# A change to a kernel

A Trainium2 kernel in raw Bass. Each change is traced through the code before it is run; then its result is given, and at the end why.

## The inputs

From the reference program:

~~~python
D_MODEL = 1024
BATCH = 1
SEQ = 256
DEPTH = 2
GRID_W = 64
CTX_LEN = 256
D_FF = 2816
CONV_WIDTH = 31
CONV_PAD = (CONV_WIDTH - 1) // 2
N_Q_HEADS = 16
N_KV_HEADS = 4
HEAD_DIM = 64
WINDOW = 128
BLOCK = 128
ROPE_BASE = 10000.0
NORM_EPS = 1e-6
N_MOD = 9
N_CONV_LAYERS = (DEPTH + 1) // 2
N_ATTN_LAYERS = DEPTH // 2
Q_DIM = N_Q_HEADS * HEAD_DIM
KV_DIM = N_KV_HEADS * HEAD_DIM
N_HEADS = D_MODEL // HEAD_DIM
MOBA_HEADS = N_HEADS // 2
DIL_HEADS = N_HEADS - MOBA_HEADS
MOBA_BLOCK = 256
MOBA_TOPK = 3
MOBA_QCHUNK = 16
DIL_PAIRS = ((128, 1), (512, 4), (2048, 16))
DIL_BLOCK = 128
NSA_HEADS = N_HEADS
NSA_GROUPS = 4
NSA_HPG = NSA_HEADS // NSA_GROUPS
NSA_CMP_LEN = 32
NSA_CMP_STRIDE = 16
NSA_CMP_HIDDEN = 2 * HEAD_DIM
NSA_SEL_BLOCK = 64
NSA_SEL_TOPN = 16
NSA_WINDOW = 512
NSA_WIN_BLOCK = 128
NSA_QCHUNK = 32
NSA_FORCE = 1.0e6
REL_BUCKETS = 32
REL_MAX_DIST = 2048
FFN_HIDDEN = -((-8 * D_MODEL) // (3 * 256)) * 256
PLE_DIM = 256
N_EVEN = (DEPTH + 1) // 2
def setup_inputs(seed=0):
    out = dict(first_inputs(seed))
    for name, value in second_inputs(seed + 1).items():
        if name != "x":
            out[name + "_2"] = value
    return out
def setup_inputs(seed=0):
    import zlib
    import numpy as np
    out = dict(_drawn_inputs(seed))
    spreads = {}
    factors = {'conv_pw1_b': 8.0,
     'conv_dw_b': 5.316,
     'conv_ln_b': 7.179,
     'conv_pw2_b': 4.038,
     'attn_sink': 8.0,
     'norm_mix_2': 8.0,
     'norm_ffn_2': 5.176,
     'norm_ple_2': 200.0,
     'qn_moba_2': 8.0,
     'kn_moba_2': 8.0,
     'qn_dil_2': 8.0,
     'kn_dil_2': 8.0,
     'qn_nsa_2': 8.0,
     'kn_cmp_2': 100.314,
     'kn_slc_2': 8.0,
     'kn_win_2': 8.0,
     'cmp_k_pos_2': 8.0,
     'cmp_k_b1_2': 64.0,
     'cmp_k_b2_2': 187.564,
     'cmp_v_pos_2': 24.371,
     'cmp_v_b1_2': 200.0,
     'cmp_v_b2_2': 64.0}
    for name, (base, spread) in spreads.items():
        noise = np.random.default_rng([zlib.crc32(name.encode()), seed]).standard_normal(out[name].shape)
        drawn = base * np.exp(spread * noise) if base else spread * noise
        out[name] = jnp.asarray(drawn.astype(out[name].dtype))
    for name, factor in factors.items():
        out[name] = (out[name] * factor).astype(out[name].dtype)
    return out
~~~

## The kernel

This version passes the check below. Parts that the changes do not touch are left out, as marked.

~~~python
from contextlib import ExitStack
import numpy as np
import concourse.bass as bass
from concourse import mybir
F32 = mybir.dt.float32
F32R = mybir.dt.float32r
ALU = mybir.AluOpType
ACT = mybir.ActivationFunctionType
AX = mybir.AxisListType
P = 128
D = 1024
DT = D // P
S = 256
# ... lines 14 to 16 left out
SLAB_K, SLAB_N = 8, 256
# ... lines 18 to 33 left out
def line_tables():
# ... lines 35 to 37 left out
    count = np.zeros(384)
# ... lines 39 to 81 left out
VCOL = {}
_at = 0
for _name, _n in VECTORS:
    VCOL[_name] = _at
# ... lines 86 to 88 left out
class Stage:
    def __init__(self, kind, slabs=0, T=S, mod=None, layer=0, ada=0, gate=None, how=None, gain=None, what=None):
        self.kind, self.slabs, self.T, self.mod, self.layer = kind, slabs, T, mod, layer
        self.ada, self.gate, self.how, self.gain, self.what = ada, gate, how, gain, what
def ffn_stages(layer, tokens, ada=0, mod=None):
    return [Stage("up", 22 + ada, T=tokens, ada=ada), Stage("down", 12, T=tokens, mod=mod)]
def make_plan():
    st = [Stage("start"), Stage("ada", 10)]
    both = 2 * S
    for layer in range(2):
# ... lines 99 to 107 left out
        if layer == 0:
            st += [Stage("pw1", 8, T=both), Stage("conv"), Stage("pw2", 4, T=both, mod=1),
                   Stage("mods", mod=2, layer=0, gate=False),
                   Stage("norm", T=both, how="mod", mod=2),
                   Stage("up", 44, T=both, ada=22), Stage("mods", mod=2, layer=0, gate=True),
                   Stage("down", 12, T=both, mod=2)]
        else:
            st += [Stage("qkv", 6), Stage("att", what="window"), Stage("wo", 4, T=S, mod=1),
                   Stage("norm", T=S, how="mod", mod=2)]
            st += ffn_stages(1, S, mod=2)
    st += [Stage("norm", T=S, how="final")]
    for layer in range(2):
        st += [Stage("norm", T=S, how="gain", gain=VCOL["norm_mix"] + DT * layer)]
        if layer == 0:
            st += [Stage("qknorm", 8, gain=VCOL["qk_gain_ab"]), Stage("vab", 4), Stage("att", what="ab")]
        else:
            st += [Stage("qknorm", 6, gain=VCOL["qk_gain_nsa"]), Stage("nsakv", 5), Stage("cmp", 2),
                   Stage("att", what="nsa")]
# ... lines 126 to 132 stand in the diff
def plan_with_counts():
    at = dict(up=0, rs=0, add=0, n=0, m=0, u=0, h=0, sq=0, sum=0, std=0, g=0, q=0, att=0, qk=0)
    plan = make_plan()
    made, before = 0, None
    for st in plan:
        st.made = made
        st.add0, st.up0, st.rs0 = at["add"], at["up"], at["rs"]
# ... lines 140 to 146 stand in the diff
            at["q"] += st.ada
        elif st.kind == "ada":
            at["q"] += st.slabs
        elif st.kind == "norm":
            st.items = 2 * DT if (st.how == "mod" and st.T == 2 * S) else DT
            st.shared = st.how == "gain"
            at["u"] += st.items // 2 if st.shared else st.items
            at["up"] += st.items // 2 if st.shared else 0
            at["rs"] += 1
            at["h"] += st.items if st.how != "final" else 0
            made = st.items
        elif st.kind == "conv":
# ... lines 159 to 161 left out
        elif st.kind == "att":
            at["att"] += 1
        elif st.kind == "qknorm":
# ... lines 165 to 167 left out
        if st.kind in ("down", "pw2", "wo"):
            at["sq"] += 4
            at["add"] += 4
        if st.kind in ("norm", "conv"):
            st.summed = st.kind == "norm" and before in ("down", "pw2", "wo")
# ... lines 173 to 179 stand in the diff
    return 16 * (n // 2 + 1)
def room(m):
    return 1 + m // 2
def freed(m):
    return 2 + m // 2
class Steps:
    def __init__(self, eng, sem):
        self.eng, self.sem, self.n, self.dyn = eng, sem, 0, 0
    def done(self, ins):
        ins.then_inc(self.sem, 1)
        self.n += 1
        self.eng.wait_ge(self.sem, self.n + self.dyn)
# ... lines 192 to 204 left out
def build(nc, slabs_d, x_d, vec_d, const_d, w2_d, tab_d, hot_d, rope_d, mask_d, p_d, out_d, stop_after=None):
# ... lines 206 to 208 left out
        end.kind = "end"
# ... lines 210 to 213 left out
    with ExitStack() as ctx:
        def sb(name, shape, dt=F32, where=ctx):
            return where.enter_context(nc.sbuf_tensor(name, shape, dt))
        def sem(name):
            return ctx.enter_context(nc.semaphore(name))
# ... lines 219 to 252 left out
        with ExitStack() as at:
# ... lines 254 to 258 left out
            sc = sb("sc", [P, 4, 512], F32, at)
# ... lines 260 to 277 left out
        with ExitStack() as cm:
            bhi = sb("bhi", [P, 2, 16, 64], F32R, cm)
            blo = sb("blo", [P, 2, 16, 64], F32R, cm)
        blk = sc[:, :, :].rearrange("p a (b c) -> p (a b) c", c=64).rearrange("p (k l) c -> p k l c", k=2)
        with ExitStack() as pl:
            pT_raw = sb("ptok", [P, 2, S], F32, pl)
            phi = sb("phi", [P, 2, S], F32R, pl)
            plo = sb("plo", [P, 2, S], F32R, pl)
            pp = sb("pp", [P, DT, S], F32, pl)
# ... lines 287 to 295 left out
        acc = ctx.enter_context(nc.psum_tensor("acc", [P, 2, 2, 512], F32))
# ... lines 297 to 304 left out
        half_used = sem("half_used")
        slab_used = sem("slab_used")
# ... lines 307 to 311 left out
        eps_ready = sem("eps_ready")
        line_pe = sem("line_pe")
# ... lines 314 to 320 stand in the diff
        sq_ready = sem("sq_ready")
        sq_added = sem("sq_added")
# ... lines 323 to 328 left out
        h_ready = sem("h_ready")
# ... lines 330 to 357 left out
        o_hi = sem("o_hi")
        o_lo = sem("o_lo")
# ... lines 360 to 369 stand in the diff
        def x_final(eng, st):
            m = st.m0
# ... lines 372 to 379 left out
        def place(st, k):
            return (k // 2, k % 2) if st.items == 2 * DT else (k, 0)
        def conv_out(j):
            e = j - PE_TILES[0]
            return acc[:, e // 2, e % 2, :]
# ... lines 385 to 411 left out
        def _(pool):
# ... lines 413 to 433 left out
            def norm_share(st):
                x_final(pool, st)
                pool.wait_ge(rs_ready, st.rs0 + 1)
                for k in range(1, st.items, 2):
                    if k >= 4:
                        pool.wait_ge(h_ready, st.h0 + k - 3)
                    nc.gpsimd.tensor_tensor(ub[:, k % 4, :], x[:, k, 0:S], rs[:, 0:S], ALU.mult).then_inc(u_pool, 1)
            def conv_share(st):
                pool.wait_ge(acc_free[(st.m0 + 1) % 2], freed(st.m0 + 1))
                n = len(POOL_TILES)
                done = 0
                for t in range(CONV_W):
                    for add in (False, True) if t else (False,):
                        for j in POOL_TILES:
# ... lines 448 to 450 left out
                            if t:
                                pool.wait_ge(conv_pool, done - n + 1)
# ... lines 453 to 464 left out
            for st in plan:
# ... lines 466 to 469 left out
                if st.kind == "down" and not skewed:
                    skewed = True
                    pool.dma_start(skew_d, bass.AP(lines_d.tensor, 0, [[0, P], [1, NH * 768]])).then_inc(skew_done, 16)
                if st.kind == "qkv":
# ... lines 474 to 477 left out
                if st.kind == "qknorm":
# ... lines 479 to 482 left out
                    pool.dma_start(bt[:, 0:8, :], bias_rows(range(0, 8), 0)).then_inc(bias_landed, 16)
                    pool.dma_start(bt[:, 8:16, :], bias_rows(range(8, 16), 1 if ab else 0)).then_inc(bias_landed, 16)
# ... lines 485 to 500 stand in the diff
            act.dma_start(vec[:, :], vec_d).then_inc(vec_landed, 16)
            act.dma_start(const[:, :], const_d).then_inc(const_landed, 16)
            act.dma_start(w2[:, :], w2_d).then_inc(const_landed, 16)
            def hi(n, i=0, per=0):
# ... lines 505 to 507 left out
                for cols, used, ready in ((FIRST, half_used, hi_half), (SECOND, slab_used, hi_ready)):
                    if n >= 2:
                        act.wait_ge(used, n - 1 + i * per)
                    nc.scalar.activation(whi[:, n % 2, cols], raw[:, n % 2, cols], ACT.Copy).then_inc(ready, 1)
            def start(st):
                act.wait_ge(vec_landed, 16)
                act.wait_ge(eps_ready, 2)
                step.done(nc.scalar.activation(cs[:, :, 0], vec[:, VCOL["c"]:VCOL["c"] + DT], ACT.Silu))
                step.done(nc.scalar.activation(cs[:, :, 1], vec[:, VCOL["c_ctx"]:VCOL["c_ctx"] + DT], ACT.Silu))
                nc.scalar.activation(c4[:, :, 0:2], cs[:, :, :], ACT.Copy).then_inc(c_ready, 1)
# ... lines 518 to 520 left out
            def ada_row(n, q, i, per):
                act.wait_ge(slab_used, n + 1 + i * per)
                if q >= 2:
                    act.wait_ge(row_turned, q - 1 + 2 * i)
                nc.scalar.activation(arow[:, q % 2, :], B[2 + q % 2][0:4, 0:SLAB_N], ACT.Copy).then_inc(row_ready, 1)
# ... lines 526 to 533 left out
            def up(st):
                both = st.ada // 2
                act.wait_ge(lines_done, 16)
                for first, count, per in ((0, both, 4), (both, 11 - both, 2)):
# ... lines 538 to 541 left out
                    with act.Fori(0, count) as i:
# ... lines 543 to 549 left out
                        act.wait_ge(slab_used, n + per // 2 + i * per)
# ... lines 551 to 558 left out
                        nc.scalar.activation(ghi[:, bass.ds(2 * first + 2 * i, 2), 0:st.T], prod[:, :, 0:st.T],
                                             ACT.Copy).then_inc(g_hi, 1)
# ... lines 561 to 572 left out
            def norm(st):
# ... lines 574 to 603 left out
            def pw1(st):
                with act.Fori(0, 4) as i:
                    act.wait_ge(slab_used, st.n0 + 1 + 2 * i)
                    act.wait_ge(acc_free[(st.m0 + 1) % 2], room(st.m0 + 1) + i)
# ... lines 608 to 610 left out
                    ins.then_inc(acc_free[st.m0 % 2], 1)
                    hi(st.n0 + 2, i, 2)
                    hi(st.n0 + 3, i, 2)
            def conv(st):
# ... lines 615 to 641 left out
                for c in range(DT):
                    act.wait_ge(u_ready, st.u0 + c + 1)
                    if c >= 2:
                        act.wait_ge(h_ready, st.h0 + c - 1)
                    step.done(nc.scalar.activation(sq[:, c % 2, :], v[:, c, :], ACT.Silu,
                                                   bias=vec[:, VCOL["ln_b"] + c:VCOL["ln_b"] + c + 1]))
                    nc.scalar.activation(hhi[:, c, :], sq[:, c % 2, :], ACT.Copy).then_inc(h_hi, 1)
            def qkv(st):
                for c in range(6):
                    n, m = st.n0 + c, st.m0 + c
                    act.wait_ge(slab_used, n + 1)
# ... lines 653 to 661 left out
            def qknorm(st):
                n, m = st.n0, st.m0
                with act.Fori(0, st.slabs // 2) as i:
                    for c in range(2):
                        act.wait_ge(slab_used, n + c + 1 + 2 * i)
# ... lines 667 to 675 left out
            def vab(st):
                with act.Fori(0, 2) as i:
                    for c in range(2):
                        m = st.m0 + c
                        act.wait_ge(slab_used, st.n0 + c + 1 + 2 * i)
                        nc.scalar.activation(
                            vt[:, :].rearrange("p (a b) -> p a b", a=2)[:, :, bass.ds(512 * i + 256 * c, S)],
                            acc[:, m % 2, :, 0:S], ACT.Copy).then_inc(acc_free[m % 2], 1)
                        hi(st.n0 + c + 2, i, 2)
            def nsakv(st):
                for c in range(5):
                    n, m = st.n0 + c, st.m0 + c
                    act.wait_ge(slab_used, n + 1)
                    a = acc[:, m % 2, :, 0:S]
                    if c < 2:
                        for half in range(2):
                            for src in range(2):
                                ins = nc.scalar.activation(
                                    craw[64 * half:64 * half + 64, c, 2 * src:2 * src + 2, 0:S - 16 * half],
                                    acc[64 * src:64 * src + 64, m % 2, :, 16 * half:S], ACT.Copy)
                    elif c < 4:
                        ins = nc.scalar.activation(
                            vt[:, 0:1024].rearrange("p (a b) -> p a b", a=2)[:, :, 256 * (c - 2):256 * (c - 1)],
                            a, ACT.Copy)
                    else:
                        ins = nc.scalar.activation(gates[:, :, :], a[:, :, 0:48], ACT.Sigmoid)
# ... lines 702 to 709 stand in the diff
                    hi(st.n0 + kv + 2)
                    nc.scalar.activation(hid[:, kv, :, :].rearrange("p a b -> p (a b)"), acc[:, m % 2, 0, 0:64],
                                         ACT.Gelu_apprx_tanh, bias=vec[:, VCOL["cmp_b1"] + kv:VCOL["cmp_b1"] + kv + 1])\
# ... lines 713 to 715 left out
                step.done(nc.scalar.activation(kf, B[1][:, 0:64], ACT.Identity,
                                               bias=vec[:, VCOL["cmp_k_b2"]:VCOL["cmp_k_b2"] + 1]))
                nc.scalar.activation(kcsq[:, :], kf, ACT.Square).then_inc(cmp_act, 1)
                act.wait_ge(cmp_pe, 3)
# ... lines 720 to 726 stand in the diff
                    nc.scalar.activation(PcT[:, g, :, :], B[1 + g % 2][:, 0:256], ACT.Copy).then_inc(cmp_act, 1)
            def copy_k(st):
                src = kraw if st.what == "window" else QK
                act.wait_ge(att_ready, st.att0 + 1)
                if st.what == "window":
                    for g in range(NKV):
                        ins = nc.scalar.activation(kd[0:64, 2 * g:2 * g + 2, :],
                                                   kraw[64 * (g % 2):64 * (g % 2) + 64, g // 2, :], ACT.Copy)
                else:
                    for j in range(8):
                        g = j % 4
                        ins = nc.scalar.activation(kd[0:64, j, :],
                                                   QK[64 * (g % 2):64 * (g % 2) + 64, 8 + 2 * (j // 4) + g // 2, :],
                                                   ACT.Copy)
                ins.then_inc(kd_act, 1)
            def att(st):
# ... lines 743 to 757 left out
                def copied(u):
# ... lines 759 to 761 left out
                    nc.scalar.activation(pT[:, u % 2, 0:keys], B[(3, 0)[u % 2]][:, 0:keys], ACT.Copy)\
                        .then_inc(pt_ready, 1)
                def out_hi(pair):
                    act.wait_ge(pv_done, 2 + A0 + 4 * pair + 4)
                    nc.scalar.activation(ohi[:, pair, :], acc[:, pair % 2, 0, 0:S], ACT.Copy).then_inc(o_hi, 1)
                exps(0)
                exps(1)
                for u in range(UNITS):
                    copied(u)
                    if u + 2 < UNITS:
                        exps(u + 2)
                    if u % 4 == 1 and u > 4:
# ... lines 774 to 787 stand in the diff
                for c in range(4):
                    n, m = st.n0 + c, st.m0 + c
                    act.wait_ge(slab_used, n + 1)
                    if c >= 2:
                        act.wait_ge(acc_free[m % 2], freed(m - 2))
                    nc.scalar.activation(gate_sb[:, :, (c % 2) * S:(c % 2 + 1) * S], acc[:, m % 2, :, 0:S],
                                         ACT.Sigmoid).then_inc(ple_gate, 1)
                    hi(n + 2)
            run = dict(start=start, ada=ada, up=up, down=residual, pw2=residual, wo=residual, norm=norm, pw1=pw1,
                       conv=conv, qkv=qkv, qknorm=qknorm, vab=vab, nsakv=nsakv, cmp=cmp_, att=att,
                       pleproj=pleproj, plegate=plegate)
            for st in plan:
                if st.kind in run:
                    run[st.kind](st)
        @block.vector
        def _(dve):
            step = Steps(dve, dve_step)
            def lo(n, i=0, per=0, halves=(0, 1)):
                if n >= NS:
                    return
                for half in halves:
                    cols, ready, low = ((FIRST, hi_half, lo_half), (SECOND, hi_ready, lo_ready))[half]
                    dve.wait_ge(ready, n + 1 + i * per)
                    nc.vector.tensor_tensor(wlo[:, n % 2, cols], raw[:, n % 2, cols],
                                            whi[:, n % 2, cols].bitcast(F32), ALU.subtract).then_inc(low, 1)
            def let_pool_load():
                nc.vector.memset(junk[:, :], 0.0).then_inc(pool_go, 1)
# ... lines 815 to 832 left out
            def mods(st):
# ... lines 834 to 851 left out
            def norm(st):
# ... lines 853 to 857 left out
                def scaled(k):
                    scaled_row(nc.vector, st, k).then_inc(u_ready, 1)
                def low(k):
                    c, s = place(st, k)
                    cols = slice(S * s, S * s + S)
                    dve.wait_ge(h_hi, st.h0 + k + 1)
                    if st.how == "mod":
                        ins = nc.vector.scalar_tensor_tensor(hlo[:, c, cols], ub[:, k % 4, :],
                                                             mB[:, st.mod, c, s:s + 1],
                                                             hhi[:, c, cols].bitcast(F32), ALU.add, ALU.subtract)
                    elif k % 2:
                        g = st.gain + c
                        ins = nc.vector.scalar_tensor_tensor(hlo[:, c, cols], ub[:, k % 4, :], vec[:, g:g + 1],
                                                             hhi[:, c, cols].bitcast(F32), ALU.mult, ALU.subtract)
                    else:
                        ins = nc.vector.tensor_tensor(hlo[:, c, cols], ub[:, k % 4, :],
                                                      hhi[:, c, cols].bitcast(F32), ALU.subtract)
                    ins.then_inc(h_ready, 1)
                if st.how == "final":
# ... lines 877 to 891 stand in the diff
                for first, count, per in ((0, both, 4), (both, 11 - both, 2)):
                    if not count:
                        continue
                    n = st.n0 + 4 * first
                    m = st.m0 + 2 * first
                    T = st.T
                    with dve.Fori(0, count) as i:
# ... lines 899 to 902 left out
                        dve.wait_ge(slab_used, n + per + i * per)
                        dve.wait_ge(g_lo, st.g0 + first + 1 + i)
                        nc.vector.tensor_tensor(prod[:, :, 0:T], gate_sb[:, :, 0:T], acc[:, (m + 1) % 2, :, 0:T],
# ... lines 906 to 909 left out
                        nc.vector.tensor_tensor(glo[:, tiles, 0:T], prod[:, :, 0:T],
                                                ghi[:, tiles, 0:T].bitcast(F32), ALU.subtract).then_inc(g_lo, 1)
            def residual(st):
# ... lines 913 to 925 left out
                with dve.Fori(0, 2) as i:
                    for c in range(2):
                        m = st.m0 + c
                        for kk in range(ks):
                            n = st.n0 + ks * c + kk
                            if kk == ks - 1:
                                dve.wait_ge(slab_used, n + 1 + i * (2 * ks))
# ... lines 933 to 950 left out
            def pw1(st):
# ... lines 952 to 954 left out
                with dve.Fori(0, 4) as i:
                    lo(st.n0 + 2, i, 2)
                    dve.wait_ge(acc_free[a], freed(st.m0) + i)
                    dve.wait_ge(slab_used, st.n0 + 2 + 2 * i)
# ... lines 959 to 966 left out
            def conv(st):
# ... lines 968 to 983 left out
                for c in range(DT):
                    nc.vector.tensor_tensor(v[:, c, :], v[:, c, :], rs[:, :], ALU.subtract).then_inc(d_ready, 1)
                dve.wait_ge(std_ready, st.std0 + 1)
                step.done(nc.vector.reciprocal(rs[:, :], rs[:, :]))
                def scaled(c):
                    g = VCOL["ln_g"] + c
                    nc.vector.scalar_tensor_tensor(v[:, c, :], v[:, c, :], vec[:, g:g + 1], rs[:, :],
                                                   ALU.mult, ALU.mult).then_inc(u_ready, 1)
                scaled(0)
                scaled(1)
                for c in range(DT):
                    dve.wait_ge(h_hi, st.h0 + c + 1)
                    nc.vector.tensor_tensor(hlo[:, c, :], sq[:, c % 2, :], hhi[:, c, :].bitcast(F32), ALU.subtract)\
                        .then_inc(h_ready, 1)
# ... lines 998 to 1014 left out
            def qknorm(st):
                let_pool_load()
                n = st.n0
                with dve.Fori(0, st.slabs // 2) as i:
# ... lines 1019 to 1021 left out
                    for c in range(2):
                        dve.wait_ge(std_ready, st.std0 + c + 1 + 2 * i)
                        step.done(nc.vector.reciprocal(prod[:, c, :], prod[:, c, :]))
                        tiles = QK[:, bass.ds(2 * c + 4 * i, 2), :]
                        nc.vector.scalar_tensor_tensor(
                            tiles, tiles, vec[:, bass.ds(st.gain + c + 2 * i, 1)],
                            prod[:, c, :].rearrange("p (a b) -> p a b", a=2), ALU.mult, ALU.mult)\
                            .then_inc(qk_done, 1)
                step.end(2, st.slabs // 2)
# ... lines 1031 to 1034 left out
            def nsakv(st):
                for c in range(5):
                    lo(st.n0 + c + 2)
# ... lines 1038 to 1044 stand in the diff
                    src = bass.AP(r.tensor, r.offset, base + [[1, 16], [S, NKV], [16, NCMP]])
                    pos = vec[:, VCOL["cmp_pos"] + 16 * kv:VCOL["cmp_pos"] + 16 * kv + 16]
# ... lines 1047 to 1058 stand in the diff
                                               ALU.mult, ALU.mult).then_inc(cmp_dve, 1)
                dve.wait_ge(cmp_pe, 2)
# ... lines 1061 to 1067 stand in the diff
                        dve.wait_ge(cmp_pe, 4 + 2 * q + par)
                        bank = B[(1, 2, 3, 0)[2 * q + par]]
                        step.done(nc.vector.tensor_tensor(
                            Pc[:, q, par:NH:2, 0:ncol], bank[:, 0:P].rearrange("p (a b) -> p a b", a=8)[:, :, 0:ncol],
                            bt[:, par:NH:2, at:S:16], ALU.add))
                    step.done(nc.vector.tensor_reduce(cst[:, 0, :], pc, AX.X, ALU.max))
# ... lines 1074 to 1080 stand in the diff
                    step.done(nc.vector.reciprocal(cst[:, 2, :], cst[:, 1, :]))
                    step.done(nc.vector.tensor_tensor(cst[:, 2, :], cst[:, 2, :], gates[:, q, 0:48:3], ALU.mult))
                    nc.vector.tensor_tensor(pc, pc, across(cst[:, 2, :], ncol, 2), ALU.mult).then_inc(cmp_dve, 1)
            def att(st):
# ... lines 1085 to 1122 left out
                def normalised(u):
# ... lines 1124 to 1134 left out
                    for s in range(w):
                        p = sc[:, b, keys * s:keys * s + keys]
                        ins = nc.vector.tensor_scalar(p, p, sp[:, 7 + s:8 + s], None, ALU.mult)
                    ins.then_inc(p_ready, 1)
                def out_lo(pair):
                    dve.wait_ge(o_hi, A0 // 4 + pair + 1)
                    nc.vector.tensor_tensor(olo[:, pair, :], acc[:, pair % 2, 0, 0:S],
                                            ohi[:, pair, :].bitcast(F32), ALU.subtract).then_inc(o_lo, 1)
                biased(0)
                biased(1)
                for u in range(UNITS):
                    normalised(u)
                    if u + 2 < UNITS:
                        biased(u + 2)
# ... lines 1149 to 1159 stand in the diff
                    m = st.m0 + c
                    dve.wait_ge(ple_gate, 4 * st.layer + c + 1)
                    t = ub[:, 2 * (c % 2):2 * (c % 2) + 2, :]
                    step.done(nc.vector.tensor_tensor(t, gate_sb[:, :, (c % 2) * S:(c % 2 + 1) * S],
                                                      pp[:, 2 * c:2 * c + 2, :], ALU.mult))
                    xx = x[:, 2 * c:2 * c + 2, 0:S]
                    nc.vector.tensor_tensor(xx, xx, t, ALU.add).then_inc(acc_free[m % 2], 1)
# ... lines 1167 to 1173 stand in the diff
        @block.tensor
        def _(pe):
            def split_mm(out, w, xx, first, last):
                nc.tensor.matmul(out, w[0], xx[0], start=first, stop=False)
                nc.tensor.matmul(out, w[0], xx[1], start=False, stop=False)
                return nc.tensor.matmul(out, w[1], xx[0], start=False, stop=last)
            def w_at(n, a, b):
                return whi[:, n % 2, a:b], wlo[:, n % 2, a:b]
# ... lines 1182 to 1187 left out
            def tiles_of(n, m, op, T, i=0, per=0, k0=0, nk=SLAB_K, first=True, last=True, paced=None):
                for k in range(nk):
                    if k == SLAB_K // 2:
                        ins.then_inc(half_used, 1)
                        second_half(n, i, per)
                    if paced:
                        pe.wait_ge(h_ready, paced.h0 - paced.made + paced.made * (k + 1) // DT)
# ... lines 1195 to 1200 left out
            def tokens_of(n, m, count, cols=SLAB_N, i=0, per=0):
                for tt in range(count):
                    o = acc[:, m % 2, tt, 0:cols] if count == 2 else \
                        acc[:, m % 2, tt // 2, SLAB_N * (tt % 2):SLAB_N * (tt % 2) + SLAB_N]
                    for k in range(SLAB_K):
                        ks = slice(P * tt, P * tt + P)
                        a = k * SLAB_N
                        if k == SLAB_K // 2:
                            if tt == 0:
                                second_half(n, i, per)
                            if tt == count - 1:
                                ins.then_inc(half_used, 1)
# ... lines 1213 to 1224 left out
            def ada_slab(n, q, i, per):
                slab_there(n, i, per)
                for k in range(SLAB_K):
                    if k == SLAB_K // 2:
                        ins.then_inc(half_used, 1)
# ... lines 1230 to 1234 left out
                ins.then_inc(slab_used, 1)
# ... lines 1236 to 1247 left out
            def norm(st):
# ... lines 1249 to 1259 left out
            def half_pair(st, c, n, m, i, per):
                slab_there(n, i, per)
                set_free(m, i, 2)
                tiles_of(n, m, (hhi, hlo), st.T, i, per, paced=st if c == 0 else None).then_inc(slab_used, 1)
            def up(st):
# ... lines 1265 to 1279 left out
            def pw1(st):
# ... lines 1281 to 1283 left out
            def residual(st):
# ... lines 1285 to 1293 left out
                with pe.Fori(0, 2) as i:
                    for c in range(2):
                        m = st.m0 + c
                        set_free(m, i, 2)
                        for kk in range(ks):
# ... lines 1299 to 1301 left out
                            tiles_of(n, m, op, st.T, i, 2 * ks, SLAB_K * kk, nk, kk == 0, kk == ks - 1,
                                     paced=st if st.kind == "pw2" and c == 0 else None).then_inc(slab_used, 1)
            def conv(st):
# ... lines 1305 to 1329 left out
            def qkv(st):
                for c in range(6):
# ... lines 1332 to 1338 left out
                    ins.then_inc(slab_used, 1)
                for j in range(5):
                    t = QK[:, 2 * j:2 * j + 2, :] if j < 4 else kraw[:, :, 0:S]
                    pe.wait_ge(acc_free[(st.m0 + j) % 2], freed(st.m0 + j))
# ... lines 1343 to 1345 left out
            def qknorm(st):
                n, m = st.n0, st.m0
                with pe.Fori(0, st.slabs // 2) as i:
                    for c in range(2):
                        slab_there(n + c, i, 2)
                        set_free(m + c, i, 2)
                        tiles_of(n + c, m + c, (hhi, hlo), S, i, 2, paced=None if c else st).then_inc(slab_used, 1)
# ... lines 1353 to 1356 left out
            def vab(st):
                with pe.Fori(0, 2) as i:
                    for c in range(2):
                        slab_there(st.n0 + c, i, 2)
                        set_free(st.m0 + c, i, 2)
                        tokens_of(st.n0 + c, st.m0 + c, 2, SLAB_N, i, 2).then_inc(slab_used, 1)
            def nsakv(st):
                for c in range(5):
                    n, m = st.n0 + c, st.m0 + c
                    slab_there(n)
                    set_free(m)
# ... lines 1368 to 1376 stand in the diff
                    for k in range(16):
                        if k == 8:
                            ins.then_inc(half_used, 1)
                            second_half(n)
                        ins = split_mm(acc[:, m % 2, 0, 0:64], w_at(n, P * k, P * k + P),
                                       (bhi[:, kv, k, :], blo[:, kv, k, :]), k == 0, k == 15)
                    ins.then_inc(slab_used, 1)
                pe.wait_ge(acc_free[st.m0 % 2], freed(st.m0))
                nc.tensor.matmul(B[1][:, 0:64], w2[:, 0:P], hid[:, 0, :, :].rearrange("p a b -> p (a b)"),
                                 start=True, stop=True).then_inc(cmp_pe, 1)
                pe.wait_ge(acc_free[(st.m0 + 1) % 2], freed(st.m0 + 1))
                for g in range(NKV):
# ... lines 1389 to 1397 stand in the diff
                        bank = B[(1, 2, 3, 0)[2 * q + par]]
                        rows = slice(64 * par, 64 * par + 64)
                        for hh in range(8):
                            g = (2 * hh + par) // 4
# ... lines 1402 to 1411 stand in the diff
                    ins.then_inc(cmp_pe, 1)
            def att(st):
# ... lines 1414 to 1416 left out
                pe.wait_ge(att_ready, st.att0 + 1)
                if st.what != "ab":
# ... lines 1419 to 1425 stand in the diff
                    rows = slice(HD * (u // 2 % 2), HD * (u // 2 % 2) + HD)
                    keys = 512 if win else P * (q + 1)
                    pe.wait_ge(s_free, A0 + u + 1)
                    for s in range(2 if nsa else 1):
                        if win:
                            kk = kd[rows, 2 * g:2 * g + 2, :].rearrange("p a b -> p (a b)")
                        elif nsa:
# ... lines 1433 to 1470 left out
                for u in range(UNITS):
                    if u + 2 < UNITS:
                        scores(u + 2)
                    turned(u)
                    if u:
# ... lines 1476 to 1494 stand in the diff
                    set_free(st.m0 + c)
                    tiles_of(st.n0 + c, st.m0 + c, (hhi, hlo), S, paced=None if c else st).then_inc(slab_used, 1)
            run = dict(start=start, ada=ada, norm=norm, up=up, pw1=pw1, down=residual, pw2=residual, wo=residual,
                       conv=conv, qkv=qkv, qknorm=qknorm, vab=vab, nsakv=nsakv, cmp=cmp_, att=att,
                       pleproj=pleproj, plegate=plegate)
            for st in plan:
                if st.kind in run:
                    run[st.kind](st)
def slabs_of(w):
    K, N = w.shape
    n = -(-N // SLAB_N)
    k = -(-K // (P * SLAB_K)) * SLAB_K
    full = np.zeros((k * P, n * SLAB_N), np.float32)
# ... lines 1508 to 1510 left out
def stream(z):
# ... lines 1512 to 1516 left out
    def ffn(wi, wo, extra=0):
# ... lines 1518 to 1521 left out
    for layer in range(2):
# ... lines 1523 to 1532 left out
    for layer in range(2):
        if layer == 0:
            qa, ka, va, qb, kb, vb = np.split(z["w_in_ab_2"][0], 6, axis=1)
            out.extend(slabs_of(np.concatenate([qa, qb, ka, kb, va, vb], 1)))
            wo = z["w_out_ab_2"][0]
        else:
# ... lines 1539 to 1542 left out
            wo = z["w_out_nsa_2"][0]
# ... lines 1544 to 1593 left out
~~~

## The check

Each version is built for the chip and then run in the instruction-level simulator with its race detector on. The run must end, and the outputs must be finite and agree with the reference within bounds. A version can fail by a data race, a semaphore race, a deadlock, NaN or inf, wrong values, a read of memory that it has not written, or a refusal by the build. The simulator fills memory that was never written with NaN and refuses most reads of bytes that still belong to an earlier tile.

## Change 1, to the kernel above

~~~diff
--- before.py
+++ after.py
@@ -126,7 +126,7 @@
         st += [Stage("wo", 4, T=S, mod=None),
                Stage("norm", T=S, how="gain", gain=VCOL["norm_ffn"] + DT * layer)]
         st += ffn_stages(layer, S)
-        st += [Stage("norm", T=S, how="gain", gain=VCOL["norm_ple"] + DT * layer),
+        st += [Stage("pleload", layer=layer), Stage("norm", T=S, how="gain", gain=VCOL["norm_ple"] + DT * layer),
                Stage("pleproj", 1, layer=layer), Stage("plegate", 4, layer=layer)]
     st += [Stage("end")]
     return st
@@ -140,7 +140,7 @@
         st.n0, st.m0, st.g0, st.q0, st.qk0, st.att0 = at["n"], at["m"], at["g"], at["q"], at["qk"], at["att"]
         st.u0, st.h0, st.sq0, st.sum0, st.std0 = at["u"], at["h"], at["sq"], at["sum"], at["std"]
         at["n"] += st.slabs
-        groups = dict(up=22, pw1=8, down=4, pw2=4, wo=4, plegate=4, pleproj=4, conv=2, cmp=2)
+        groups = dict(up=22, pw1=8, down=4, pw2=4, wo=4, plegate=4, pleproj=2, conv=2, cmp=2)
         at["m"] += st.slabs if st.kind in ("qkv", "qknorm", "vab", "nsakv") else groups.get(st.kind, 0)
         if st.kind == "up":
             at["g"] += 11
@@ -173,7 +173,7 @@
             at["sq"] += 0 if st.summed else DT
             at["sum"] += 1 if st.summed else DT
             at["std"] += 1
-        if st.kind != "mods":
+        if st.kind not in ("mods", "pleload"):
             before = st.kind
     return plan, at["n"]
 def landed(n):
@@ -314,7 +314,6 @@
         c_ready = sem("c_ready")
         row_ready = sem("row_ready")
         row_turned = sem("row_turned")
-        ple_pe = sem("ple_pe")
         ple_gate = sem("ple_gate")
         kd_dve = sem("kd_dve")
         kd_act = sem("kd_act")
@@ -360,10 +359,12 @@
         cmp_pe = sem("cmp_pe")
         cmp_dve = sem("cmp_dve")
         cmp_act = sem("cmp_act")
+        blk_hi = sem("blk_hi")
+        blk_lo = sem("blk_lo")
         vm_landed = sem("vm_landed")
         vm_zero = sem("vm_zero")
         p_landed = sem("p_landed")
-        p_hi = sem("p_hi")
+        p_split = sem("p_split")
         pool_go = sem("pool_go")
         stored = sem("stored")
         block = ctx.enter_context(nc.Block())
@@ -485,16 +486,22 @@
                     if not ab:
                         nc.gpsimd.memset(Vm[:, :, :], 0.0).then_inc(vm_zero, 1)
                         nc.gpsimd.memset(Pc[:, :, :, :], 0.0).then_inc(vm_zero, 1)
+                        nc.gpsimd.memset(sc[:, :, :], 0.0).then_inc(vm_zero, 1)
                 if st.kind == "cmp":
-                    pool.wait_ge(vm_zero, 2)
-                    pool.wait_ge(cmp_dve, 5)
+                    pool.wait_ge(vm_zero, 3)
+                    pool.wait_ge(cmp_dve, 4)
                     for hl in range(4):
                         pool.dma_start(Vm[32 * hl:32 * hl + NCMP, hl:NH:4, :], vcmp[0:NCMP, :, :])\
                             .then_inc(vm_landed, 16)
-                if st.kind == "pleproj":
+                if st.kind == "pleload":
                     go += 1
                     pool.wait_ge(pool_go, go)
                     pool.dma_start(pT_raw[:, :, :], p_d[st.layer]).then_inc(p_landed, 16)
+                    pool.wait_ge(p_landed, 16 * (st.layer + 1))
+                    nc.gpsimd.tensor_copy(phi[:, :, :], pT_raw[:, :, :]).then_inc(p_split, 1)
+                    pool.wait_ge(p_split, 2 * st.layer + 1)
+                    nc.gpsimd.tensor_tensor(plo[:, :, :], pT_raw[:, :, :], phi[:, :, :].bitcast(F32), ALU.subtract)\
+                        .then_inc(p_split, 1)
         @block.scalar
         def _(act):
             step = Steps(act, act_step)
@@ -702,8 +709,9 @@
                     ins.then_inc(acc_free[m % 2], 1)
                     hi(n + 2)
             def cmp_(st):
-                act.wait_ge(cmp_dve, 2)
-                nc.scalar.activation(bhi[:, :, :, :], blk, ACT.Copy).then_inc(cmp_act, 1)
+                for kv in range(2):
+                    act.wait_ge(cmp_dve, kv + 1)
+                    nc.scalar.activation(bhi[:, kv], blk[:, kv], ACT.Copy).then_inc(blk_hi, 1)
                 for kv in range(2):
                     m = st.m0 + kv
                     act.wait_ge(slab_used, st.n0 + kv + 1)
@@ -720,7 +728,7 @@
                 nc.scalar.activation(kcr[:, :], B[2][:, 0:64], ACT.Sqrt, bias=eps[:, 0:1], scale=1.0 / HD)\
                     .then_inc(cmp_act, 1)
                 for q, ncol in ((0, 7), (1, NCMP)):
-                    act.wait_ge(cmp_dve, 6 + q)
+                    act.wait_ge(cmp_dve, 5 + q)
                     nc.scalar.activation(Pc[:, q, :, 0:ncol], Pc[:, q, :, 0:ncol], ACT.Exp).then_inc(cmp_act, 1)
                 for g in range(NKV):
                     act.wait_ge(cmp_pe, 8 + g)
@@ -774,14 +782,11 @@
                         out_hi(u // 4 - 1)
                 out_hi(DT - 1)
             def pleproj(st):
-                act.wait_ge(p_landed, 16 * (st.layer + 1))
-                nc.scalar.activation(phi[:, :, :], pT_raw[:, :, :], ACT.Copy).then_inc(p_hi, 1)
-                for c in range(4):
-                    m = st.m0 + c
-                    done, count = ((ple_pe, 2 * st.layer + 1), (half_used, st.n0 + 1),
-                                   (ple_pe, 2 * st.layer + 2), (slab_used, st.n0 + 1))[c]
-                    act.wait_ge(done, count)
-                    nc.scalar.activation(pp[:, 2 * c:2 * c + 2, :], acc[:, m % 2, :, 0:S], ACT.Copy)\
+                for half, used in enumerate((half_used, slab_used)):
+                    m = st.m0 + half
+                    act.wait_ge(used, st.n0 + 1)
+                    nc.scalar.activation(pp[:, 4 * half:4 * half + 4, :].rearrange("p a b -> p (a b)"),
+                                         acc[:, m % 2].rearrange("p a b -> p (a b)"), ACT.Copy)\
                         .then_inc(acc_free[m % 2], 1)
                 hi(st.n0 + 2)
             def plegate(st):
@@ -877,15 +882,13 @@
                     for k in range(st.items):
                         scaled(k)
                     return
-                scaled(0)
-                scaled(2 if st.shared else 1)
+                for k in (0, 2) if st.shared else (0, 1, 2):
+                    scaled(k)
                 for k in range(st.items):
                     low(k)
-                    if not st.shared:
-                        if k + 2 < st.items:
-                            scaled(k + 2)
-                    elif k % 2 and k + 3 < st.items:
-                        dve.wait_ge(h_ready, st.h0 + k)
+                    if k + 3 < st.items and (k % 2 or not st.shared):
+                        if k:
+                            dve.wait_ge(h_ready, st.h0 + k)
                         scaled(k + 3)
             def up(st):
                 both = st.ada // 2
@@ -1038,7 +1041,7 @@
             def cmp_(st):
                 dve.wait_ge(acc_free[st.m0 % 2], room(st.m0))
                 dve.wait_ge(acc_free[(st.m0 + 1) % 2], room(st.m0 + 1))
-                step.done(nc.vector.memset(sc[:, :, :], 0.0))
+                dve.wait_ge(vm_zero, 3)
                 for kv in range(2):
                     r = craw[:, kv, 0, 0:1]
                     base = [list(r.ap[0])]
@@ -1047,12 +1050,13 @@
                     pos = bass.AP(pos.tensor, pos.offset, [list(pos.ap[0]), [1, 16], [0, NKV], [0, NCMP]])
                     dst = blk[:, kv].rearrange("p l (t c) -> p l t c", t=NKV)[:, :, :, 0:NCMP]
                     nc.vector.tensor_tensor(dst, src, pos, ALU.add).then_inc(cmp_dve, 1)
-                dve.wait_ge(cmp_act, 1)
-                nc.vector.tensor_tensor(blo[:, :, :, :], blk, bhi[:, :, :, :].bitcast(F32), ALU.subtract)\
-                    .then_inc(cmp_dve, 1)
+                for kv in range(2):
+                    dve.wait_ge(blk_hi, kv + 1)
+                    nc.vector.tensor_tensor(blo[:, kv], blk[:, kv], bhi[:, kv].bitcast(F32), ALU.subtract)\
+                        .then_inc(blk_lo, 1)
                 for c in range(2):
                     lo(st.n0 + c + 2)
-                dve.wait_ge(cmp_act, 3)
+                dve.wait_ge(cmp_act, 2)
                 step.done(nc.vector.reciprocal(kcr[:, :], kcr[:, :]))
                 kf = kcmp[:, :, :].rearrange("p a b -> p (a b)")
                 nc.vector.scalar_tensor_tensor(kf, kf, vec[:, VCOL["kn_cmp"]:VCOL["kn_cmp"] + 1], kcr[:, :],
@@ -1061,7 +1065,6 @@
                 nc.vector.tensor_tensor(vcmp[:, :, :], B[3][0:16, 0:256].rearrange("p (a b) -> p a b", a=4),
                                         across(w2[0:16, 192:256], 4), ALU.add).then_inc(cmp_dve, 1)
                 dve.wait_ge(bias_landed, 64)
-                dve.wait_ge(vm_zero, 2)
                 for q, ncol, at in ((0, 7, P + 31), (1, NCMP, 31)):
                     pc = Pc[:, q, :, 0:ncol]
                     for par in range(2):
@@ -1074,7 +1077,7 @@
                     nc.vector.tensor_tensor(pc, pc, across(cst[:, 0, :], ncol, 2), ALU.subtract).then_inc(cmp_dve, 1)
                 for q, ncol in ((0, 7), (1, NCMP)):
                     pc = Pc[:, q, :, 0:ncol]
-                    dve.wait_ge(cmp_act, 4 + q)
+                    dve.wait_ge(cmp_act, 3 + q)
                     step.done(nc.vector.tensor_tensor(pc, pc, across(valid[:, q, 0:ncol], NH), ALU.mult))
                     step.done(nc.vector.tensor_reduce(cst[:, 1, :], pc, AX.X, ALU.add))
                     step.done(nc.vector.tensor_scalar(cst[:, 1, :], cst[:, 1, :], 1.0, None, ALU.max))
@@ -1149,11 +1152,9 @@
                     if u % 4 == 1 and u > 4:
                         out_lo(u // 4 - 1)
                 out_lo(DT - 1)
+            def pleload(st):
+                let_pool_load()
             def pleproj(st):
-                let_pool_load()
-                dve.wait_ge(p_hi, 2 * st.layer + 1)
-                nc.vector.tensor_tensor(plo[:, :, :], pT_raw[:, :, :], phi[:, :, :].bitcast(F32), ALU.subtract)\
-                    .then_inc(p_hi, 1)
                 lo(st.n0 + 2)
             def plegate(st):
                 for c in range(4):
@@ -1167,7 +1168,7 @@
                     lo(st.n0 + c + 2)
             run = dict(start=start, ada=ada, mods=mods, up=up, down=residual, pw2=residual, wo=residual, norm=norm,
                        pw1=pw1, conv=conv, qkv=qkv, qknorm=qknorm, vab=vab, nsakv=nsakv, cmp=cmp_, att=att,
-                       pleproj=pleproj, plegate=plegate)
+                       pleload=pleload, pleproj=pleproj, plegate=plegate)
             for st in plan:
                 if st.kind in run:
                     run[st.kind](st)
@@ -1368,9 +1369,9 @@
                     ins = tiles_of(n, m, (hhi, hlo), S) if c < 2 else tokens_of(n, m, 2, SLAB_N if c < 4 else 48)
                     ins.then_inc(slab_used, 1)
             def cmp_(st):
-                pe.wait_ge(cmp_dve, 3)
                 for kv in range(2):
                     m = st.m0 + kv
+                    pe.wait_ge(blk_lo, kv + 1)
                     set_free(m)
                     n = st.n0 + kv
                     slab_there(n)
@@ -1389,9 +1390,9 @@
                     ins = nc.tensor.matmul(B[3][0:16, HD * g:HD * g + HD], hid[:, 1, 2 * (g % 2) + g // 2, :],
                                            w2[:, P:P + HD], start=True, stop=True)
                 ins.then_inc(cmp_pe, 1)
-                pe.wait_ge(cmp_act, 2)
+                pe.wait_ge(cmp_act, 1)
                 nc.tensor.matmul(B[2][:, 0:64], headones, kcsq[:, :], start=True, stop=True).then_inc(cmp_pe, 1)
-                pe.wait_ge(cmp_dve, 5)
+                pe.wait_ge(cmp_dve, 3)
                 pe.wait_ge(qk_done, 2 + st.qk0)
                 for q, ncol in ((0, 7), (1, NCMP)):
                     for par in range(2):
@@ -1402,10 +1403,10 @@
                             ins = nc.tensor.matmul(bank[:, 16 * hh:16 * hh + ncol], QK[rows, hh, P * q:P * q + P],
                                                    kcmp[rows, 2 * (g % 2) + g // 2, 0:ncol], start=True, stop=True)
                         ins.then_inc(cmp_pe, 1)
-                pe.wait_ge(cmp_dve, 9)
+                pe.wait_ge(cmp_dve, 8)
                 for g in range(NKV):
                     if g >= 2:
-                        pe.wait_ge(cmp_act, 6 + g - 2)
+                        pe.wait_ge(cmp_act, 5 + g - 2)
                     for q in range(2):
                         ins = nc.tensor.transpose(B[1 + g % 2][:, P * q:P * q + P],
                                                   Pc[:, q, 4 * g:4 * g + 4, :].rearrange("p a b -> p (a b)"), ident)
@@ -1419,7 +1420,7 @@
                     pe.wait_ge(kd_dve, 2 if nsa else 1)
                     pe.wait_ge(kd_act, 2 if nsa else 1)
                 if nsa:
-                    pe.wait_ge(cmp_act, 9)
+                    pe.wait_ge(cmp_act, 8)
                     pe.wait_ge(vm_landed, 64)
                 def scores(u):
                     q, tile, g = u % 2, u // 4, u // 8
@@ -1476,19 +1477,19 @@
                         values(u - 1)
                 values(UNITS - 1)
             def pleproj(st):
-                pe.wait_ge(p_hi, 2 * st.layer + 2)
+                pe.wait_ge(p_split, 2 * st.layer + 2)
                 slab_there(st.n0)
-                for c in range(4):
-                    m = st.m0 + c
+                for half in range(2):
+                    m = st.m0 + half
                     set_free(m)
-                    if c == 2:
+                    if half:
                         second_half(st.n0)
-                    for t in range(2):
+                    for j in range(4):
                         for k in range(2):
-                            a = (2 * c + k) * SLAB_N + t * P
-                            ins = split_mm(acc[:, m % 2, t, 0:S], w_at(st.n0, a, a + P), (phi[:, k, :], plo[:, k, :]),
-                                           k == 0, k == 1)
-                    ins.then_inc((ple_pe, half_used, ple_pe, slab_used)[c], 1)
+                            a = (2 * (2 * half + j // 2) + k) * SLAB_N + (j % 2) * P
+                            ins = split_mm(acc[:, m % 2, j // 2, S * (j % 2):S * (j % 2) + S], w_at(st.n0, a, a + P),
+                                           (phi[:, k, :], plo[:, k, :]), k == 0, k == 1)
+                    ins.then_inc(slab_used if half else half_used, 1)
             def plegate(st):
                 for c in range(4):
                     slab_there(st.n0 + c)
~~~

### Trace

1. The hunks, in the diff's order:
   - Plan: a `pleload` stage goes in front of the PLE norm; `pleproj` takes 2 groups instead of 4; `before` skips `pleload`.
   - Semaphores: `ple_pe` and `p_hi` go; `blk_hi`, `blk_lo` and `p_split` come.
   - Pool: zeroes `sc` in the NSA `qknorm` (`vm_zero` 3); `cmp` waits `cmp_dve` 4; it now makes `phi` and `plo`.
   - Scalar: `bhi` per kv on `blk_hi`; exp waits 5+q; `pleproj` has two wide copies into `pp`.
   - Vector: norm runs three rows ahead; the `sc` memset goes; `blo` per kv on `blk_lo`; `cmp_act` waits drop by 1; `pleload` added.
   - Tensor: per-kv `blk_lo` waits; `cmp_act` 1; `cmp_dve` 3 and 8; PcT pacing 5+g-2; `cmp_act` 8 in att; `pleproj` in halves.

2. Does `pleload` keep the `pool_go` pairing and the overlays safe? Vector runs `let_pool_load()` once per `pleload`, and Pool adds one to `go` once, so the counts match. The memset follows the down stage's loop, whose last trip waits on `slab_used` for the last slab, so Tensor's reads of the down operand are over by then. Whether `sq` shares bytes with `ptok` depends on allocations left out; the printed lines show no overlap.

3. Is the Pool split ordered?
   - Layer 0: `p_landed` 16, copy makes `p_split` 1, Pool waits 1, the subtract makes 2, Tensor waits 2.
   - Layer 1: 32, then 3 and 4.
   - All operands are in SBUF, which Pool may access. The self-wait matters, and `pool.wait_ge(p_split, 2 * st.layer + 1)` supplies it.

   The layer 1 DMA over `pT_raw` follows Vector's `pool_go`, which lies behind the layer 0 plegate and so behind Tensor's wait on `p_split` 2. That closes the reuse.

4. Do the `pleproj` halves address the same data? Half 0, j=0: tile 0, a=0, bank 0, columns 0:256. Half 0, j=3, k=1: a=(2*1+1)*256+128=896, bank 1, columns 256:512, ending at slab column 1024, exactly the first half. Half 1, j=3, k=1: a=7*256+128=1920, tile 7. The flattened accumulator offset is 256*j, matching `pp[4*half+j]`. Per the Trainium skill's PSUM page, `first_mm` clears the whole bank's bits over the written quadrants. Each j group finishes both k before the next starts, so no open sum is lost. With two groups each parity gets one `acc_free` increment, and the later m counts shrink by two together, keeping `room(m)` exact.

5. Norm with three rows ahead: could `scaled(k+3)` overwrite a live `ub` slot?
   - Non-shared, k=0: slot 3, not yet used by this norm.
   - k=1: slot 0, wait h0+1, meaning low(0) is complete.
   - k=7: slot 2, wait h0+7, low(6) complete.
   - k=12 of 16: row 15, slot 3, wait h0+12, low(11) complete.

   low(k-1) itself waited for `h_hi`, so Scalar's read is over too. The shared form still issues 0, 2, 4, 6. No cycle, since the waited value comes from an already issued row.

6. Who zeroes `sc` before cmp? Pool's memset makes `vm_zero` 3, and Vector's `dve.wait_ge(vm_zero, 3)` precedes the block builds. That wait also covers Pc, whose later wait was removed. Scalar's and Vector's accesses to `blk` follow from it. Whether a qknorm temporary shares bytes with `sc` rests on unprinted allocations.

7. The kv pipeline. Block adds make `cmp_dve` 1 and 2; Scalar waits 1 then 2 and makes `blk_hi` 1 and 2; Vector waits these and makes `blk_lo` 1 and 2; Tensor waits the matching value. Each buffer half has its writer and waiter.

8. Recount `cmp_act`: kcsq 1, sqrt 2, exps 3 and 4, PcT 5 to 8. Waits: Tensor 1 before headones, Vector 2 before the reciprocal, 3+q before valid, Tensor 5+g-2 for reuse of the PcT banks, att 8. All agree.

9. Recount `cmp_dve`: block adds 1 and 2, kcmp scaling 3, vcmp 4, the two max subtractions 5 and 6, the two last multiplies 7 and 8. Before, `blo` was 3, kcmp 4, vcmp 5, then 6 to 9. Pool's 4 means vcmp; Scalar's 5+q is right; Tensor's 8 is right. Tensor's other wait went from 5 to 3: a drop of two where one increment was removed. It formerly meant vcmp, now only kcmp.

10. Does anything after that wait need vcmp? Vector's `nc.vector.tensor_tensor(vcmp[:, :, :], B[3][0:16, 0:256]...` reads B[3] and makes `cmp_dve` 4. Tensor then runs `bank = B[(1, 2, 3, 0)[2 * q + par]]`:
    - q=0, par=0: B[1];
    - q=0, par=1: B[2];
    - q=1, par=0: B[3], writing all 128 partitions from column 0 at `16 * hh`.

    Columns 0 to 127 on partitions 0 to 15 are bytes vcmp reads.

11. Could another wait order the two? `pe.wait_ge(qk_done, 2 + st.qk0)` concerns qknorm. The loop between is `bank`, `rows`, the hh loop and the increment of `cmp_pe`, with no wait. Vector's wait on `cmp_pe` 2 orders only the earlier value projection before its read. Its `cmp_pe` 4+2q+par waits sit after vcmp and hold Vector, not Tensor. So from `cmp_dve` 3 Tensor may reach B[3] while vcmp reads it. Sixteen small matmuls come first, which gives time but no order.

12. B[1] and B[2] on the same wait: Scalar's copy of B[1] precedes kcsq, and its sqrt of B[2] precedes the reciprocal behind kcmp, so value 3 covers both. Only B[3] is left bare. The PSUM page of the Trainium skill says accesses by two engines must be guarded per bank and quadrant, and here the very addresses coincide.

13. Weighing: the split, pleproj, norm and counts elsewhere close. The forecast is a data race on PSUM B[3] between Tensor's q=1, par=0 compressed scores and Vector's vcmp read, unordered on every schedule and so visible to the race detector even if the values come out right.

Verdict before the run: it fails with a data race (chance of passing: 6 in 100).

### Result

The version failed with a data race.

~~~text
PsumBankConflict: PSUM bank conflict (core 0): PE WRITE(bank7) and the earlier DVE READ(bank7) both use PSUM bank 7, partitions 0-31, and nothing orders them: the earlier instruction is DVE instruction #1727 and engine PE is only synchronized with DVE instructions through #1726.
Prior Instruction I-6169 : DVE TensorTensor wait:S[cmp_pe]>=2 out=[dt.float32@vcmp_set:[[256, 16], [1, 256]]] in=[dt.float32@bank7_set:[[512, 16], [1, 256]], dt.float32@w2_set+192:[[256, 16], [0, 4], [1, 64]]] op=AluOpType.add  update:S[cmp_dve]++1
Current Instruction I-12273 :  PE Matmult out=[dt.float32@bank7_set:[[512, 128], [1, 15]]] in=[dt.float32@kcmp_set:[[64, 64], [1, 15]], dt.float32@QK_set+128:[[4096, 64], [1, 128]]] start_tensor_calc=True stop_tensor_calc=True tile_size=(64, 128) tile_position=(0, 0) 
~~~

## Trying a fix

Step 10 found it. Bank 7 is `B[3]`: DVE #1727, I-6169, reads it for `vcmp` and makes `cmp_dve` 4, while Tensor's wait for 3 reaches only #1726, the `kcmp` scaling. I-12273, 15 columns wide, is the q=1, par=0 score matmul. Tensor needs count 4 before that write.

~~~diff
--- before.py
+++ after.py
@@ -1393,5 +1393,5 @@
                 pe.wait_ge(cmp_act, 1)
                 nc.tensor.matmul(B[2][:, 0:64], headones, kcsq[:, :], start=True, stop=True).then_inc(cmp_pe, 1)
-                pe.wait_ge(cmp_dve, 3)
+                pe.wait_ge(cmp_dve, 4)
                 pe.wait_ge(qk_done, 2 + st.qk0)
                 for q, ncol in ((0, 7), (1, NCMP)):
~~~

Count 4 is made by the `vcmp` add itself, so every score matmul follows its read of `B[3]`. That add waits only for `cmp_pe` 2, which Tensor made earlier, so no cycle arises. The other `cmp_dve` and `cmp_act` counts recount correctly. The remaining risk is a second fault behind this one: unprinted allocations that share bytes with `sc`, zeroed early by Pool, or with `ptok`, `phi` and `plo`, filled early by the PLE load. Chance of passing: 77 in 100.

The patched version passed the check.

The run confirms that the patched wait cures the fault in the simulator; the version was not run on a chip. It orders all four score groups behind the `vcmp` read, though q=0 writes only `B[1]` and `B[2]`. That gives up the overlap which the change's 3 allowed. A wait for 4 just before the q=1, par=0 group would keep it for the q=0 groups; that form was not run. The pass tests the change's other hunks only together.

## Why change 1 failed

The deciding rule comes from the message, and the Trainium skill's PSUM page agrees: accesses by two engines to one bank and 32-partition quadrant must be ordered by a semaphore. Before the change, Tensor's wait for 5 counted the vcmp add and gave that order. By that page a chip could raise `PSUM_COLLISION` and give the reader wrong data, and the scores could overwrite `B[3]` first. How often the timing allows it was not run.

The trace in hindsight. Steps 9 to 11 decided it, and they hold: recounting `cmp_dve`, naming the dropped producer, then following the bank tuple. Steps 2 and 6 left questions open on unprinted allocations. The patched version's run showed no fault from those allocations, nor from the hunks of steps 3 to 8, in the simulator only.

To carry over. When a semaphore loses one increment and its waits are renumbered, name the producer each old wait value meant and check that the new value still means it. A wait that drops by more than the increments removed before it has lost a producer. That is a fault where nothing else orders what the producer read or wrote before a conflicting access after the wait, so check the buffers and PSUM banks used after the wait.
